# A change to a kernel

A Trainium2 kernel in Tile. Each change is traced through the code before it is run; then its result is given, and at the end why.

## The inputs

From the reference program:

~~~python
D_MODEL = 1024
BATCH = 1
SEQ = 512
DEPTH = 2
N_MIXERS = 2
N_A = (DEPTH + 1) // 2
N_B = DEPTH // 2
MLA_HEADS = 16
MLA_Q_RANK = 512
MLA_KV_RANK = 256
MLA_NOPE = 64
MLA_ROPE = 32
MLA_V = 64
MLA_IN = MLA_Q_RANK + MLA_KV_RANK + MLA_ROPE
DSA_HEADS = 16
DSA_KV_HEADS = 4
DSA_GROUP = DSA_HEADS // DSA_KV_HEADS
DSA_HEAD_DIM = 64
IDX_HEADS = 8
IDX_DIM = 64
TOPK_MAX = 256
DSA_IN = (DSA_HEADS * DSA_HEAD_DIM + 2 * DSA_KV_HEADS * DSA_HEAD_DIM
          + IDX_HEADS * IDX_DIM + IDX_DIM + IDX_HEADS)
MEM_LEN = 256
XA_HEADS = 4
XA_HEAD_DIM = D_MODEL // XA_HEADS
FFN_HIDDEN = -(-8 * D_MODEL // (3 * 256)) * 256
REL_BUCKETS = 32
REL_MAX_DIST = 128
Q_BLOCK = 128
ROPE_BASE = 10000.0
LN_EPS = 1e-5
RMS_EPS = 1e-6
ALPHA = (2 * DEPTH) ** 0.25
BETA = (8 * DEPTH) ** -0.25
kernel_name = "hybrid_mla_dsa_deepnorm_block"
gather_rows = jax.vmap(lambda table, idx: table[idx])
_drawn_inputs = setup_inputs
def setup_inputs(seed: int = 0) -> dict:
    key = jax.random.key(seed)
    ks = jax.random.split(key, 24)
    f32 = jnp.float32
    def w(k, shape, fan_in, scale=1.0):
        return jax.random.normal(k, shape, f32) * (fan_in ** -0.5) * scale
    x = jax.random.normal(ks[0], (BATCH, SEQ, D_MODEL), f32)
    mem = jax.random.normal(ks[1], (BATCH, MEM_LEN, D_MODEL), f32)
    offset = jax.random.randint(ks[2], (BATCH, 1), 0, 1024, dtype=jnp.int32)
    positions = (offset + jnp.arange(SEQ, dtype=jnp.int32)[None, :]).astype(jnp.int32)
    rel_bias = jax.random.normal(ks[3], (REL_BUCKETS, DSA_HEADS), f32) * 0.5
    return {
        "x": x,
        "mem": mem,
        "positions": positions,
        "rel_bias": rel_bias,
        "mla_w_in": w(ks[4], (N_A, D_MODEL, MLA_IN), D_MODEL),
        "mla_q_norm": 1.0 + 0.01 * jax.random.normal(ks[5], (N_A, MLA_Q_RANK), f32),
        "mla_w_uq": w(ks[6], (N_A, MLA_Q_RANK, MLA_HEADS * (MLA_NOPE + MLA_ROPE)), MLA_Q_RANK),
        "mla_kv_norm": 1.0 + 0.01 * jax.random.normal(ks[7], (N_A, MLA_KV_RANK), f32),
        "mla_w_ukv": w(ks[8], (N_A, MLA_KV_RANK, MLA_HEADS * (MLA_NOPE + MLA_V)), MLA_KV_RANK),
        "mla_w_o": w(ks[9], (N_A, MLA_HEADS * MLA_V, D_MODEL), MLA_HEADS * MLA_V, BETA),
        "dsa_w_in": w(ks[10], (N_B, D_MODEL, DSA_IN), D_MODEL),
        "dsa_w_o": w(ks[11], (N_B, DSA_HEADS * DSA_HEAD_DIM, D_MODEL), DSA_HEADS * DSA_HEAD_DIM, BETA),
        "xa_w_q": w(ks[12], (DEPTH, D_MODEL, D_MODEL), D_MODEL),
        "xa_w_kv": w(ks[13], (DEPTH, D_MODEL, 2 * D_MODEL), D_MODEL),
        "xa_w_o": w(ks[14], (DEPTH, D_MODEL, D_MODEL), D_MODEL, BETA),
        "ffn_w_in": w(ks[15], (DEPTH, D_MODEL, 2 * FFN_HIDDEN), D_MODEL),
        "ffn_w_down": w(ks[16], (DEPTH, FFN_HIDDEN, D_MODEL), FFN_HIDDEN, BETA),
        "ln_g": 1.0 + 0.01 * jax.random.normal(ks[17], (DEPTH, 3, D_MODEL), f32),
        "ln_b": 0.01 * jax.random.normal(ks[18], (DEPTH, 3, D_MODEL), f32),
    }
def setup_inputs(seed=0):
    import zlib
    import numpy as np
    out = dict(_drawn_inputs(seed))
    spreads = {}
    factors = {'mla_q_norm': 8.0, 'mla_kv_norm': 8.0}
    for name, (base, spread) in spreads.items():
        noise = np.random.default_rng([zlib.crc32(name.encode()), seed]).standard_normal(out[name].shape)
        drawn = base * np.exp(spread * noise) if base else spread * noise
        out[name] = __import__('jax').numpy.asarray(drawn.astype(out[name].dtype))
    for name, factor in factors.items():
        out[name] = (out[name] * factor).astype(out[name].dtype)
    return out
~~~

## The kernel

This version passes the check below. Parts that the changes do not touch are left out, as marked.

~~~python
import math
from contextlib import ExitStack
import numpy as np
import concourse.bass as bass
import concourse.tile as tile
from concourse import mybir
from concourse.masks import make_identity
from concourse._compat import with_exitstack
F32 = mybir.dt.float32
FR = mybir.dt.float32r
I32 = mybir.dt.int32
AF = mybir.ActivationFunctionType
ALU = mybir.AluOpType
AX = mybir.AxisListType
PSUM = bass.MemoryType.PSUM
DRAM = bass.MemoryType.DRAM
P = 128
S = 512
D = 1024
NT = S // P
NK = D // P
MEM = 256
FFN = 2816
NJ = FFN // P
FFN_GROUPS = ((0, 4), (4, 8), (8, 12), (12, 16), (16, 22))
NG = len(FFN_GROUPS) - 1
FS = FFN_GROUPS[NG][0] * P
ALPHA = 4.0 ** 0.25
LN_EPS = 1e-5
RMS_EPS = 1e-6
BIG = 2.0 ** 100
TOPK = 128
GW = 640
WARM = 8
INV_FREQ = [1.0, 0.5623413324356079, 0.3162277638912201, 0.17782793939113617,
# ... lines 36 to 38 left out
BUCKET_LO = [0, 1, 2, 3, 4, 5, 6, 7, 8, 9, 10, 11, 12, 13, 14, 15, 16, 19, 21, 24, 27, 31, 35, 40,
# ... lines 40 to 48 left out
    lo = np.array(BUCKET_LO, np.float32)
    hi = np.concatenate([lo[1:], [np.float32(3e38)]])
    lo[0] = -3e38
# ... lines 52 to 54 left out
    oh = ((d[None] >= lo[:, None]) & (d[None] < hi[:, None])).astype(np.float32)
    return c, oh
@with_exitstack
def tile_hybrid_mla_dsa_deepnorm_block(ctx: ExitStack, tc: tile.TileContext, A: dict, out: bass.AP):
    nc = tc.nc
    cp = ctx.enter_context(tc.tile_pool(name="cp", bufs=1))
    wp = ctx.enter_context(tc.tile_pool(name="wp", bufs=5))
    tp = ctx.enter_context(tc.tile_pool(name="tp", bufs=2))
    pp = ctx.enter_context(tc.tile_pool(name="pp", bufs=4, space=PSUM))
    dp = ctx.enter_context(tc.tile_pool(name="dp", bufs=1, space=DRAM))
    uid = [0]
    def nm(s):
        uid[0] += 1
        return f"{s}_{uid[0]}"
    def t2(dt=F32, shape=(P, 512)):
        return tp.tile(list(shape), dt, tag="t2", name=nm("t2"), bufs=37)
    def t8(dt=FR, shape=(P, 4, 512)):
        return tp.tile(list(shape), dt, tag="t8", name=nm("t8"), bufs=9)
    def small(n=1):
        return tp.tile([P, n], F32, tag="sm", name=nm("sm"), bufs=32)
    def bank(tag, shape=(P, 512)):
        return pp.tile(list(shape), F32, tag=tag, name=nm("ps"))
    def split(h, l, src, eng=None):
        nc.scalar.copy(h, src)
        (eng or nc.vector).tensor_tensor(l, src, h.bitcast(F32), op=ALU.subtract)
    def split_pe(h, l, ps):
        nc.scalar.copy(h, ps)
        nc.tensor.matmul(ps, identn, h, start=False, stop=True, skip_group_check=True)
        nc.scalar.copy(l, ps)
    def chunk(src, shape, eng=None):
        n = int(np.prod(shape[1:]))
        raw = wp.tile([P, 1024], F32, tag="raw", name=nm("raw"), bufs=4)
        nc.sync.dma_start(raw[:, :n], src)
        h = wp.tile([P, 1024], FR, tag="wh", name=nm("wh"))
        l = wp.tile([P, 1024], FR, tag="wl", name=nm("wl"))
        split(h[:, :n], l[:, :n], raw[:, :n], eng)
        if len(shape) == 2:
            return h[:, :n], l[:, :n]
        k = shape[1]
        return (h[:, :n].rearrange("p (k m) -> p k m", k=k), l[:, :n].rearrange("p (k m) -> p k m", k=k))
    def mm3(ps, st, mv, start, stop, more=False):
        nc.tensor.matmul(ps, st[0], mv[0], start=start, stop=False, skip_group_check=more)
        nc.tensor.matmul(ps, st[0], mv[1], start=False, stop=False, skip_group_check=more)
        nc.tensor.matmul(ps, st[1], mv[0], start=False, stop=stop, skip_group_check=more)
    ident = cp.tile([P, P], F32, name="ident")
    make_identity(nc, ident)
    warm = pp.tile([P, 512], F32, tag="b", name="warm")
    for _ in range(WARM):
        nc.tensor.matmul(warm[:, 0:P], ident, ident, start=True, stop=True)
    identr = cp.tile([P, P], FR, name="identr")
    nc.vector.tensor_copy(identr, ident)
    identn = cp.tile([P, P], FR, name="identn")
# ... lines 107 to 111 left out
    cst = cp.tile([P, 8], F32, name="cst")
    mhalf = cp.tile([P, 1], F32, name="mhalf")
    nc.gpsimd.memset(mhalf, -0.5)
    X = [None, None]
    def x_of(tt):
        return X[tt // 2][:, tt % 2]
    def load_x(src):
        for i in range(2):
            X[i] = t8(F32, (P, 2, D))
            nc.sync.dma_start(X[i], src[2 * P * i:2 * P * i + 2 * P, :].rearrange("(t p) d -> p t d", p=P))
    xsp = dp.tile([S, D], F32, name="xsp")
    scr = dp.tile([5, 16, P, GW], F32, name="scr")
    vscr = dp.tile([16, GW], F32, name="vscr")
    flag = cp.tile([1, 1], I32, name="flag")
    ones = cp.tile([P, 1], F32, name="ones")
    nc.gpsimd.memset(ones, 1.0)
    def hi_lo(src, rows, cols):
        res = []
        for op, arg in ((ALU.arith_shift_right, 16), (ALU.bitwise_and, 0xFFFF)):
            i_ = t2(I32)
            f_ = t2()
            nc.vector.tensor_scalar(i_[:rows, :cols], src, arg, None, op0=op)
            nc.vector.tensor_copy(f_[:rows, :cols], i_[:rows, :cols])
            res.append(f_)
        return res
    raw_x = [t8(F32) for _ in range(2)]
    raw_w = [wp.tile([P, 4, 256], F32, tag="raw", name=nm("raw"), bufs=4) for _ in range(2)]
# ... lines 139 to 147 left out
    NR, NC = 73, 7
    def general_bias():
# ... lines 150 to 170 left out
        with tc.If(r != 0):
            pk_, pq_ = t2(I32), tp.tile([P, NT], I32, tag="sm", name=nm("sm"), bufs=32)
# ... lines 173 to 216 left out
        for oh, (lo, hi) in zip(ohs, cols):
            nc.sync.dma_start(oh[0:32, 0:hi - lo], A["onehot"][:, lo:hi])
        yield
        for oh, (lo, hi) in zip(ohs, cols):
# ... lines 221 to 226 left out
    def bias_rows(h):
        dst = scr[0, h]
        nc.sync.dma_start(bass.AP(tensor=dst.tensor, offset=dst.offset, ap=[[GW + 1, P], [1, GW - 1]]),
                          vscr[h:h + 1, 0:GW - 1].broadcast_to((P, GW - 1)))
    def rstd_of(var, scale, eps):
        a = small()
        nc.gpsimd.tensor_scalar(a, var, scale, eps, op0=ALU.mult, op1=ALU.add)
        b = small()
        nc.gpsimd.tensor_tensor(b, a, mhalf, op=ALU.pow)
        return b
    def k_of(tiles, k):
        h, l = tiles[k // 4]
        return h[:, k % 4], l[:, k % 4]
    def load_ln(i, j):
        gb = t8(F32, (P, 2, D))
        nc.sync.dma_start(gb[:, 0], A["ln_g"][i, j:j + 1].broadcast_to((P, D)))
        nc.sync.dma_start(gb[:, 1], A["ln_b"][i, j:j + 1].broadcast_to((P, D)))
        return gb
    LASTS = (((0, 512), (512, 1024)), ((0, 704), (704, 1024)))
    TAIL = ((0, 256), (256, 512))
    class Norm:
        def __init__(self, gb, last=False, spill=False):
            self.gb, self.last, self.spill = gb, last, spill
            self.stats = {}
            self.XT = None if last else [(t8(), t8()) for _ in range(2)]
        def stat(self, tt, n, c0=0, c1=512):
            if tt not in self.stats:
                self.stats[tt] = small(24)
                self.ns = {**getattr(self, "ns", {}), tt: 0}
            i = self.ns[tt]
            self.ns[tt] += 1
            nc.vector.bn_stats(self.stats[tt][:, 6 * i:6 * i + 6], x_of(tt)[:, 512 * n + c0:512 * n + c1])
        def finish(self, tt):
# ... lines 260 to 288 left out
            if self.spill:
                nc.sync.dma_start(xsp[P * tt:P * tt + P, :], x_of(tt))
    def residual(ps, tt, n, first, c0=0, c1=512):
        x = x_of(tt)[:, 512 * n + c0:512 * n + c1]
        ps = ps[:, c0:c1]
        if first:
            nc.vector.scalar_tensor_tensor(x, x, ALPHA, ps, op0=ALU.mult, op1=ALU.add)
        else:
            nc.vector.tensor_tensor(x, x, ps, op=ALU.add)
    def out_proj(src, w, kc, norm, first):
        nk = 2 * kc
        for n in range(2):
            ws = [chunk(w(n, c), (P, 2, 512)) for c in range(kc)] if n else None
            if n == 0:
                ps = [bank("b") for _ in range(NT)]
                for c in range(kc):
                    wh, wl = chunk(w(n, c), (P, 2, 512))
                    for i in range(2):
                        k = 2 * c + i
                        sh, sl = src(k)
                        for tt in range(NT):
                            ts_ = slice(P * tt, P * tt + P)
                            mm3(ps[tt], (sh[:, ts_], sl[:, ts_]), (wh[:, i], wl[:, i]), k == 0, k == nk - 1)
                for tt in range(NT):
                    residual(ps[tt], tt, n, first)
                    if norm:
                        norm.stat(tt, n)
            else:
                for tt in range(NT):
                    ts_ = slice(P * tt, P * tt + P)
                    parts = TAIL if norm.last and tt == NT - 1 else ((0, 512),)
                    for c0, c1 in parts:
                        p1 = bank("b")
                        for k in range(nk):
                            sh, sl = src(k)
                            wh, wl = ws[k // 2]
                            mm3(p1[:, c0:c1], (sh[:, ts_], sl[:, ts_]), (wh[:, k % 2, c0:c1], wl[:, k % 2, c0:c1]), k == 0, k == nk - 1)
                        if tt and c0 == 0:
                            norm.finish(tt - 1)
                        residual(p1, tt, n, first, c0, c1)
                        norm.stat(tt, n, c0, c1)
                norm.finish(NT - 1)
    HALVES = ((0, 256), (256, 512))
    def proj(ps, w, XT, cols):
        for k in range(NK):
            xh, xl = k_of(XT, k)
            mm3(ps[:, cols[0]:cols[1]], (w[0][:, k], w[1][:, k]),
                (xh[:, cols[0]:cols[1]], xl[:, cols[0]:cols[1]]), k == 0, k == NK - 1)
    def proj_tiles(ws, XT, halves):
        pss = [bank("a") for _ in ws]
        if halves:
            for cols in HALVES:
                for ps, w in zip(pss, ws):
                    proj(ps, w, XT, cols)
        else:
            for ps, w in zip(pss, ws):
                proj(ps, w, XT, (0, 512))
        return pss
    class Softmax:
        def __init__(self, parts):
            self.parts = parts
            self.nb, self.sm = small(4), small(4)
        def exp(self, i, src, scale, in1=None):
            Sx, nb = self.parts[i], self.nb[:, i:i + 1]
            if in1 is not None:
                nc.vector.tensor_tensor_reduce(out=Sx, in0=src, in1=in1, op0=ALU.add, op1=ALU.min,
                                               scale=-scale, scalar=3e38, accum_out=nb)
                src, scale = Sx, -1.0
            else:
                nc.vector.tensor_reduce(nb, src, axis=AX.X, op=ALU.max)
                nc.vector.tensor_scalar(nb, nb, -scale, None, op0=ALU.mult)
            nc.scalar.activation(Sx, src, AF.Exp, bias=nb, scale=scale, accum_out=self.sm[:, i:i + 1])
        def bcast(self, dst):
            rc = small(4)
            nc.vector.reciprocal(rc, self.sm)
            nc.gpsimd.tensor_copy(dst, rc.unsqueeze(2).broadcast_to((P, 4, 64)))
            return self.parts
        def normalise(self):
            rc = small(4)
            nc.vector.reciprocal(rc, self.sm)
            for i, Sx in enumerate(self.parts):
                nc.vector.tensor_scalar(Sx, Sx, rc[:, i:i + 1], None, op0=ALU.mult)
            return self.parts
    def ts_of(tt):
        return slice(P * tt, P * tt + P)
    XT = [(t8(), t8()) for _ in range(2)]
# ... lines 375 to 377 left out
    def trig():
# ... lines 379 to 384 left out
        for _ in range(2):
# ... lines 386 to 390 left out
        MAGIC = 1.5 * 2.0 ** 23
# ... lines 392 to 410 left out
    TK, T0, T1 = t2(), t2(), t2()
# ... lines 412 to 414 left out
    for c in range(4):
        h, l = XT[c // 2]
        rx, rw = raw_x[c // 2], raw_w[c // 2]
        if c % 2 == 0:
            wh = wp.tile([P, 4, 256], FR, tag="wh", name=nm("wh"))
            wl = wp.tile([P, 4, 256], FR, tag="wl", name=nm("wl"))
        step = 1 if c == 0 else 2
# ... lines 422 to 443 left out
    steps = trig()
    def rms_t(ps, n, tt, g, dst):
        jk = t2()
        ss = small()
        nc.scalar.activation(jk[:, :n], ps[:, :n], AF.Square, accum_out=ss)
        rs = rstd_of(ss, 1.0 / n, RMS_EPS)
        cn = t2()
        nc.vector.scalar_tensor_tensor(cn[:, :n], ps[:, :n], rs, g, op0=ALU.mult, op1=ALU.mult)
        pt = bank("b", (P, 4, P))
        for k in range(n // P):
            nc.tensor.transpose(pt[:, k], cn[:, P * k:P * k + P], ident)
        ts_ = slice(P * tt, P * tt + P)
        split(dst[0][:, :, ts_], dst[1][:, :, ts_], pt[:, 0:n // P])
    MSC = 96.0 ** -0.5
    wts = {}
    V = {}
    OF = {}
# ... lines 461 to 469 left out
        ts_ = slice(P * kt, P * kt + P)
# ... lines 471 to 476 left out
        ps = bank("a")
# ... lines 478 to 506 left out
        pr, e = h // 2, h % 2
# ... lines 508 to 524 left out
        nc.vector.tensor_tensor(tq, pq, (T0, T1)[e], op=ALU.mult)
# ... lines 526 to 528 left out
    def mla_scores(h, q):
# ... lines 530 to 533 left out
        for qt in range(NT):
            n = P * (qt + 1)
            N = max(n, 256)
# ... lines 537 to 541 left out
    def mla_t(h, sx):
        pr, e = h // 2, h % 2
        if e == 0:
            OF[pr] = t2(), t2(F32, (P, 4, 2, 64))
        of, rb = OF[pr]
        Ss = sx.bcast(rb[:, :, e])
        PT = []
# ... lines 549 to 562 left out
        pr, e = h // 2, h % 2
        of, rb = OF[pr]
# ... lines 565 to 591 left out
    for h in range(16):
        PT = mla_t(h, Ss.pop(h))
# ... lines 594 to 606 left out
    def load_mem():
        m = []
        for c in range(2):
            raw = wp.tile([P, 4, 256], F32, tag="raw", name=nm("raw"), bufs=4)
            nc.sync.dma_start(raw, A["memT"][c])
            for i in range(2):
                h, l = t2(FR, (P, 2, 256)), t2(FR, (P, 2, 256))
                split(h, l, raw[:, 2 * i:2 * i + 2])
                m += [(h[:, 0], l[:, 0]), (h[:, 1], l[:, 1])]
        return m
    def xa_kv(i, hd, m):
        pk = bank("a", (P, 2, 256))
        for dt in range(2):
            wh, wl = chunk(A["xa_k"][i, 2 * hd + dt], (P, NK, P))
            for k in range(NK):
                mm3(pk[:, dt], (wh[:, k], wl[:, k]), m[k], k == 0, k == NK - 1)
        Kt = (t2(FR, (P, 2, 256)), t2(FR, (P, 2, 256)))
        split(Kt[0], Kt[1], pk)
        ws = [chunk(A["xa_v"][i, hd, c], (P, 4, 256)) for c in range(2)]
        pv = bank("a", (P, 2, 256))
        for mt in range(2):
            for k in range(NK):
                ms = slice(P * mt, P * mt + P)
                w = ws[k // 4]
                mm3(pv[:, mt], (m[k][0][:, ms], m[k][1][:, ms]), (w[0][:, k % 4], w[1][:, k % 4]), k == 0, k == NK - 1)
        Vt = (t2(FR, (P, 2, 256)), t2(FR, (P, 2, 256)))
        split(Vt[0], Vt[1], pv)
        return Kt, Vt
    def cross(i, XT, m, kv0):
        OT = []
        kvs = {0: kv0}
        def q_proj(hd):
            ws = [chunk(A["xa_q"][i, 2 * hd + dt], (P, NK, P)) for dt in range(2)]
            pq = proj_tiles(ws, XT, hd == 0)
            Q = []
            for dt in range(2):
                q = (t2(FR), t2(FR))
                split(q[0], q[1], pq[dt])
                Q.append(q)
            return Q
        def scores(hd, Q):
            Kt = kvs[hd][0]
            Sp = [t2(), t2()]
            sx = Softmax([Sp[qt // 2][:, 256 * (qt % 2):256 * (qt % 2) + 256] for qt in range(NT)])
            for qt in range(NT):
                ps = bank("b")
                ts_ = slice(P * qt, P * qt + P)
                for dt in range(2):
                    mm3(ps[:, 0:256], (Q[dt][0][:, ts_], Q[dt][1][:, ts_]), (Kt[0][:, dt], Kt[1][:, dt]), dt == 0, dt == 1)
                sx.exp(qt, ps[:, 0:256], 1.0 / 16.0)
            return sx
        def pv(hd, sx):
            Ss = sx.normalise()
            Vt = kvs[hd][1]
            PT = []
            for mb in range(2):
                pt = bank("a")
                for qt in range(NT):
                    nc.tensor.transpose(pt[:, P * qt:P * qt + P], Ss[qt][:, P * mb:P * mb + P], ident)
                p_ = (t2(FR), t2(FR))
                split(p_[0], p_[1], pt)
                PT.append(p_)
            for dt in range(2):
                po = bank("a")
                ds_ = slice(P * dt, P * dt + P)
                for mb in range(2):
                    mm3(po, (Vt[0][:, mb, ds_], Vt[1][:, mb, ds_]), PT[mb], mb == 0, mb == 1)
                o = (t2(FR), t2(FR))
                split(o[0], o[1], po)
                OT.append(o)
        Q = q_proj(0)
        for hd in range(4):
            Ss = scores(hd, Q)
            if hd < 3:
                Q = q_proj(hd + 1)
                kvs[hd + 1] = xa_kv(i, hd + 1, m)
            pv(hd, Ss)
        return OT
    def sp_operands(e, o):
        lo, hi = slice(0, 256), slice(256, 512)
        s12, s34 = t2(), t2()
        g = nc.gpsimd
        a11, oh, ol = t2(FR), t2(FR), t2(FR)
        split(a11[:, lo], a11[:, hi], e[:, lo])
        split(oh, ol, o)
        g.tensor_tensor(s12[:, lo], e[:, hi], o[:, hi], op=ALU.add)
        g.tensor_tensor(s12[:, hi], s12[:, lo], e[:, lo], op=ALU.subtract)
        g.tensor_tensor(s34[:, lo], e[:, lo], e[:, hi], op=ALU.subtract)
        g.tensor_tensor(s34[:, hi], o[:, lo], s12[:, hi], op=ALU.subtract)
        s12h, s12l, s34h, s34l = t2(FR), t2(FR), t2(FR), t2(FR)
        split(s12h, s12l, s12)
        split(s34h, s34l, s34)
        return {"A11": (a11[:, lo], a11[:, hi]), "A12": (oh[:, lo], ol[:, lo]), "A22": (oh[:, hi], ol[:, hi]),
                "S1": (s12h[:, lo], s12l[:, lo]), "S2": (s12h[:, hi], s12l[:, hi]),
                "S3": (s34h[:, lo], s34l[:, lo]), "S4": (s34h[:, hi], s34l[:, hi])}
    def sp_weights(src):
        r1, r2, r3 = t8(F32), t8(F32), t8(F32)
        nc.sync.dma_start(r1, src[:, 0:4])
        nc.sync.dma_start(r2, src[:, 4:8])
        def half(r, i):
            return r[:, 2 * i:2 * i + 2].rearrange("p a b -> p (a b)")
        B11, B12, B22, B21, T2, T3 = half(r1, 0), half(r1, 1), half(r2, 0), half(r2, 1), half(r3, 0), half(r3, 1)
        g = nc.gpsimd
        g.tensor_tensor(T3, B22, B12, op=ALU.subtract)
        g.tensor_tensor(B12, B12, B11, op=ALU.subtract)
        g.tensor_tensor(T2, B22, B12, op=ALU.subtract)
        return {"B11": B11, "T1": B12, "B22": B22, "B21": B21, "T2": T2, "T3": T3}
    def sp_steps(pairs, W, touched):
        c1, c2 = [bank("b"), bank("b")], [bank("b"), bank("b")]
        def radd(ps, tt, n):
            x = x_of(tt)[:, 512 * n:512 * n + 512]
            if (tt, n) in touched:
                nc.vector.tensor_tensor(x, x, ps, op=ALU.add)
            else:
                nc.vector.scalar_tensor_tensor(x, x, ALPHA, ps, op0=ALU.mult, op1=ALU.add)
                touched.add((tt, n))
        prods = (("A11", "B11", c1, True, (0, 0)), ("A12", "B21", c2, True, (0, 0)),
                 ("S2", "T2", c1, False, (0, 1)), ("S1", "T1", c2, True, (2, 1)),
                 ("S4", "B22", c2, False, (0, 1)), ("S3", "T3", c1, False, (2, 1)),
                 ("A22", "T4", c1, False, (2, 0)))
        for op, wn, ps, start, (t0, n) in prods:
            h = wp.tile([P, 1024], FR, tag="wh", name=nm("wh"))
            l = wp.tile([P, 1024], FR, tag="wl", name=nm("wl"))
            split(h, l, W[wn])
            if wn == "B21":
                nc.gpsimd.tensor_tensor(W["B21"], W["B21"], W["T2"], op=ALU.subtract)
                W["T4"] = W["B21"]
            yield
            for t in range(2):
                ts_ = slice(P * t, P * t + P)
                for i, pr in enumerate(pairs):
                    cs = slice(512 * i, 512 * i + 512)
                    mm3(ps[t], (pr[op][0][:, ts_], pr[op][1][:, ts_]), (h[:, cs], l[:, cs]),
                        start and i == 0, i == len(pairs) - 1, not start)
                radd(ps[t], t0 + t, n)
            yield
    def up_operands(XT):
        (b1h, b1l), (b2h, b2l) = XT
        lo, hi = slice(0, 256), slice(256, 512)
        ops = {"B11": [(b1h[:, k, lo], b1l[:, k, lo]) for k in range(4)],
               "B21": [(b2h[:, k, lo], b2l[:, k, lo]) for k in range(4)],
               "B22": [(b2h[:, k, hi], b2l[:, k, hi]) for k in range(4)],
               "T1": [], "T2": [], "T3": [], "T4": []}
        g = nc.gpsimd
        for kp in range(2):
            c1, c2 = slice(256 * kp, 256 * kp + 256), slice(512 + 256 * kp, 768 + 256 * kp)
            q = {n: t2(F32, (P, 2, 256)) for n in ("T1", "T2", "T3", "T4")}
            g.tensor_tensor(q["T1"], X[1][:, :, c1], X[0][:, :, c1], op=ALU.subtract)
            g.tensor_tensor(q["T3"], X[1][:, :, c2], X[1][:, :, c1], op=ALU.subtract)
            g.tensor_tensor(q["T2"], X[1][:, :, c2], q["T1"], op=ALU.subtract)
            g.tensor_tensor(q["T4"], X[0][:, :, c2], q["T2"], op=ALU.subtract)
            for n in ("T3", "T2", "T4", "T1"):
                pt = bank("b", (P, 2, 2, P))
                for k in range(2):
                    for tt in range(2):
                        nc.tensor.transpose(pt[:, k, tt], q[n][:, tt, P * k:P * k + P], ident)
                pt = pt.rearrange("p k t n -> p k (t n)")
                if n == "T1":
                    h, l = b1h[:, 2 * kp:2 * kp + 2, hi], b1l[:, 2 * kp:2 * kp + 2, hi]
                else:
                    h, l = t2(FR, (P, 2, 256)), t2(FR, (P, 2, 256))
                split(h, l, pt)
                ops[n] += [(h[:, k], l[:, k]) for k in range(2)]
        return ops
    def up_weights(src, W):
        r1, r2 = (wp.tile([P, 1024], F32, tag="raw", name=nm("raw"), bufs=4) for _ in range(2))
        lo, hi = slice(0, 512), slice(512, 1024)
        nc.sync.dma_start(r2, src[1])
        nc.sync.dma_start(r1, src[0])
        g = nc.gpsimd
        def km(a, c):
            return a[:, c].rearrange("p (k m) -> p k m", k=4)
        def both(r, names):
            h = wp.tile([P, 1024], FR, tag="wh", name=nm("wh"))
            l = wp.tile([P, 1024], FR, tag="wl", name=nm("wl"))
            split(h, l, r)
            for n, c in zip(names, (lo, hi)):
                W[n] = km(h, c), km(l, c)
        h, l = t2(FR), t2(FR)
        split(h, l, r2[:, hi])
        W["A22"] = km(h, lo), km(l, lo)
        g.tensor_tensor(r2[:, hi], r1[:, lo], r2[:, hi], op=ALU.add)
        g.tensor_tensor(r1[:, lo], r2[:, lo], r1[:, lo], op=ALU.subtract)
        yield
        both(r2, ("A11", "S1"))
        g.tensor_tensor(r2[:, lo], r2[:, hi], r2[:, lo], op=ALU.subtract)
        g.tensor_tensor(r2[:, hi], r1[:, hi], r2[:, lo], op=ALU.subtract)
        yield
        both(r2, ("S2", "S4"))
        yield
        both(r1, ("S3", "A12"))
        yield
    def up_block(W, prep, ops, steps):
        next(prep, None)
        pa, pc = bank("a"), bank("a")
        lo, hi = slice(0, 256), slice(256, 512)
        a, b, c = pa[:, lo], pc[:, hi], pc[:, lo]
        def prod(ps, w, x, start):
            for k in range(4):
                mm3(ps, (W[w][0][:, k], W[w][1][:, k]), ops[x][k], start and k == 0, k == 3, True)
        sg, t = t2(), t2()
        prod(a, "A11", "B11", True)
        nc.scalar.copy(sg[:, lo], a)
        prod(c, "S1", "T1", True)
        nc.scalar.copy(t[:, hi], c)
        next(steps, None)
        next(prep, None)
        prod(a, "S2", "T2", False)
        nc.scalar.copy(t[:, lo], a)
        prod(c, "S4", "B22", False)
        nc.vector.tensor_tensor(sg[:, hi], c, t[:, lo], op=ALU.add)
        next(steps, None)
        next(prep, None)
        prod(a, "S3", "T3", False)
        nc.vector.tensor_tensor(t[:, hi], a, t[:, hi], op=ALU.add)
        prod(b, "A12", "B21", True)
        nc.vector.tensor_tensor(sg[:, lo], b, sg[:, lo], op=ALU.add)
        next(steps, None)
        next(prep, None)
        nc.scalar.activation(sg, sg, AF.Silu)
        prod(a, "A22", "T4", False)
        nc.vector.tensor_tensor(sg[:, hi], t[:, hi], sg[:, hi], op=ALU.mult)
        nc.vector.tensor_tensor(sg[:, lo], a, sg[:, lo], op=ALU.mult)
        next(steps, None)
        return sg
    def ffn(i, XT, norm_of, between=None):
        touched = set()
        steps = iter(())
        def gate(pg, pu):
            sg = t2()
            nc.scalar.activation(sg, pg, AF.Silu)
            nc.vector.tensor_tensor(sg, pu, sg, op=ALU.mult)
            return sg
        def ahead(j):
            W = {}
            return W, up_weights(A["ffn_in"][i, j], W) if j < NJ else iter(())
        H = []
        for gi, (j0, j1) in enumerate(FFN_GROUPS):
            last = gi == len(FFN_GROUPS) - 1
            if between:
                next(between, None)
            pairs = []
            if not last:
                W = sp_weights(A["ffn_dg"][i, gi])
            for j in range(j0, j1, 2):
                if j == 0:
                    pss = proj_tiles([chunk(A["ffn_in"][i, jj, gu], (P, NK, P)) for jj in (j, j + 1) for gu in range(2)],
                                     XT, True)
                    W2, prep = ahead(2)
                    ops = up_operands(XT)
                    eo = [gate(pss[2 * jj], pss[2 * jj + 1]) for jj in range(2)]
                else:
                    eo = []
                    for jj in (j, j + 1):
                        now, (W2, prep) = (W2, prep), ahead(jj + 1)
                        for _ in now[1]:
                            pass
                        eo.append(up_block(now[0], prep, ops, steps))
                if last:
                    for sg in eo:
                        hh = (t2(FR), t2(FR))
                        split(hh[0], hh[1], sg)
                        H.append(hh)
                else:
                    pairs.append(sp_operands(*eo))
            if not last:
                steps = sp_steps(pairs, W, touched)
        norm = norm_of()
        out_proj(lambda k: H[k], lambda n, c: A["ffn_dl"][i, n, c], len(H) // 2, norm, False)
        return norm
    mem = load_mem()
    norm = Norm(load_ln(0, 0))
    out_proj(lambda k: OTs[k], lambda n, c: A["mla_o"][n, c], 4, norm, True)
    kv0 = xa_kv(0, 0, mem)
    OT = cross(0, norm.XT, mem, kv0)
    norm = Norm(load_ln(0, 1))
    out_proj(lambda k: OT[k], lambda n, c: A["xa_o"][0, n, c], 4, norm, True)
    norm = ffn(0, norm.XT, lambda: Norm(load_ln(0, 2), spill=True), general_bias())
    r = nc.values_load(flag[0:1, 0:1], engines=(mybir.EngineType.SP,), min_val=0, max_val=1)
    XT = norm.XT
    def stack_q(ps, QA, QB):
        nc.scalar.copy(QA[0:64], ps[0:64])
        nc.scalar.copy(QB[64:128], ps[64:128])
        nc.vector.tensor_tensor(QA[64:128], ps[0:64], QA[0:64].bitcast(F32), op=ALU.subtract)
        nc.vector.tensor_tensor(QB[0:64], ps[64:128], QB[64:128].bitcast(F32), op=ALU.subtract)
    def stack_q_pool(ps, QA, QB):
        f = t2()
        nc.scalar.copy(f, ps)
        nc.scalar.copy(QA[0:64], ps[0:64])
        nc.scalar.copy(QB[64:128], ps[64:128])
        nc.gpsimd.tensor_tensor(QA[64:128], f[0:64], QA[0:64].bitcast(F32), op=ALU.subtract)
        nc.gpsimd.tensor_tensor(QB[0:64], f[64:128], QB[64:128].bitcast(F32), op=ALU.subtract)
    wvs = [chunk(A["w_vi"][:, 264 * k0:264 * k1], (P, k1 - k0, 264)) for k0, k1 in ((0, 3), (3, 6), (6, 8))]
    VD = t8(FR, (P, 4, 4, P))
    wi = cp.tile([P, NT, 8], F32, name="wi")
    for tt in range(NT):
        pv = bank("a")
        ts_ = slice(P * tt, P * tt + P)
        for k in range(NK):
            xh, xl = k_of(XT, k)
            w = wvs[k // 3]
            mm3(pv[:, 0:264], (xh[:, ts_], xl[:, ts_]), (w[0][:, k % 3], w[1][:, k % 3]), k == 0, k == NK - 1)
        pv4 = pv[:, 0:256].rearrange("p (g d) -> p g d", g=4)
        split(VD[:, tt, :, 0:64], VD[:, tt, :, 64:128], pv4)
        nc.vector.tensor_scalar(wi[:, tt], pv[:, 256:264], 8.0 ** -0.5, None, op0=ALU.mult)
    (pk,) = proj_tiles([chunk(A["w_ki"], (P, NK, P))], XT, False)
    KIA, KIB = t2(FR), t2(FR)
    split(KIA, KIB, pk)
    masks = [None] + [t2() for _ in range(1, NT)]
    for j in range(4):
        (pq,) = proj_tiles([chunk(A["w_qi"][j], (P, NK, P))], XT, False)
        qi = (t2(FR), t2(FR))
        stack_q(pq, qi[0], qi[1])
        for qt in range(1, NT):
            n = P * (qt + 1)
            ts_ = slice(P * qt, P * qt + P)
            acc = masks[qt]
            for e in range(2):
# ... lines 925 to 942 left out
    MK = t8()
    nc.vector.tensor_copy(MK[:, 0, 0:256], mk0f[:, 0:256])
    masks[0] = MK[:, 0]
    def topk(qt, its):
        n = P * (qt + 1)
        acc = masks[qt]
        for it in its:
            m8 = tp.tile([P, 8], F32, tag="m8", name=nm("m8"), bufs=4)
            nc.vector.max(out=m8, in_=acc[:, :n])
            nc.vector.match_replace(out=acc[:, :n], in_to_replace=m8, in_values=acc[:, :n], imm_value=-3e38)
        if its[-1] < TOPK // 8 - 1:
            return
        mk = MK[:, qt]
        nc.vector.tensor_scalar(mk[:, :n], acc[:, :n], -2e38, -BIG, op0=ALU.is_gt, op1=ALU.mult)
        masks[qt] = mk
    todo = [(qt, [i]) for qt in range(1, NT) for i in range(TOPK // 8)]
    NTK, NTI = 5, 1
    KA, KB = [], []
    for j in range(2):
        for _ in range(2):
# ... lines 963 to 975 left out
    Q = []
    for j in range(8):
        for _ in range(min(NTK, len(todo))):
# ... lines 979 to 989 left out
    def dsa_scores(qt, g):
        n = P * (qt + 1)
        N = max(n, 256)
        ts_ = slice(P * qt, P * qt + P)
# ... lines 994 to 1005 left out
    def dsa_t(qt, g, sx):
        rb = t2(F32, (P, 4, 64))
        Ss = sx.bcast(rb)
        PT = []
# ... lines 1010 to 1020 left out
    def dsa_pv(qt, g, rb, PT):
        ts_ = slice(P * qt, P * qt + P)
# ... lines 1023 to 1028 left out
        OF = t2(F32, (P, 2, P))
# ... lines 1030 to 1041 left out
    LA = 12
    Ss, PT = {}, {}
    def run_s(i):
        if i < 16:
            Ss[i] = dsa_scores(*items[i])
    def run_t(i):
        PT[i] = dsa_t(*items[i], Ss.pop(i))
# ... lines 1049 to 1057 left out
        for _ in range(NTI):
# ... lines 1059 to 1065 left out
    OT = cross(1, norm.XT, mem, kv0)
# ... lines 1067 to 1069 left out
def _fm(w):
    k, m = w.shape
    return w.reshape(k // P, P, m // P, P).transpose(2, 1, 0, 3).reshape(m // P, P, k)
def _tm(w, kk, n):
    k, m = w.shape
    return w.reshape(k // (P * kk), kk, P, m // n, n).transpose(3, 0, 2, 1, 4).reshape(m // n, k // (P * kk), P, kk * n)
def _quarters(w):
    w = w.reshape(NG, 2, 2, P, 2, 512)
    q = [w[:, :, a, :, b].transpose(0, 2, 1, 3) for a, b in ((0, 0), (0, 1), (1, 1), (1, 0))]
    return np.concatenate(q, 2)
def layout(inputs):
    I = {k: np.asarray(v) for k, v in inputs.items()}
# ... lines 1082 to 1127 left out
def kernel(**inputs):
# ... lines 1129 to 1133 left out
    A = {k: nc.dram_tensor(f"in_{k}_dram", v.shape, mybir.dt.from_np(v.dtype), kind="ExternalInput").ap()
         for k, v in f.items()}
    out = nc.dram_tensor("out_0_dram", (S, D), F32, kind="ExternalOutput").ap()
# ... lines 1137 to 1141 left out
~~~

## The check

Each version is built for the chip and then run in the instruction-level simulator with its race detector on. The run must end, and the outputs must be finite and agree with the reference within bounds. A version can fail by a data race, a semaphore race, a deadlock, NaN or inf, wrong values, a read of memory that it has not written, or a refusal by the build. The simulator fills memory that was never written with NaN and refuses most reads of bytes that still belong to an earlier tile. Tile gives a tile its slot at its first write; tiles of one tag take their slots in the order in which the code first writes them, while other ready work may be reordered; a deadlock over slots is found when the kernel is built.

## Change 1, to the kernel above

~~~diff
--- before.py
+++ after.py
@@ -682,23 +682,33 @@
                 kvs[hd + 1] = xa_kv(i, hd + 1, m)
             pv(hd, Ss)
         return OT
-    def sp_operands(e, o):
+    def sp_operands(e, o, ops):
         lo, hi = slice(0, 256), slice(256, 512)
-        s12, s34 = t2(), t2()
         g = nc.gpsimd
         a11, oh, ol = t2(FR), t2(FR), t2(FR)
         split(a11[:, lo], a11[:, hi], e[:, lo])
         split(oh, ol, o)
+        ops.update(A11=(a11[:, lo], a11[:, hi]), A12=(oh[:, lo], ol[:, lo]), A22=(oh[:, hi], ol[:, hi]))
+        yield
+        s12, s34 = t2(), t2()
         g.tensor_tensor(s12[:, lo], e[:, hi], o[:, hi], op=ALU.add)
         g.tensor_tensor(s12[:, hi], s12[:, lo], e[:, lo], op=ALU.subtract)
         g.tensor_tensor(s34[:, lo], e[:, lo], e[:, hi], op=ALU.subtract)
         g.tensor_tensor(s34[:, hi], o[:, lo], s12[:, hi], op=ALU.subtract)
+        yield
         s12h, s12l, s34h, s34l = t2(FR), t2(FR), t2(FR), t2(FR)
         split(s12h, s12l, s12)
         split(s34h, s34l, s34)
-        return {"A11": (a11[:, lo], a11[:, hi]), "A12": (oh[:, lo], ol[:, lo]), "A22": (oh[:, hi], ol[:, hi]),
-                "S1": (s12h[:, lo], s12l[:, lo]), "S2": (s12h[:, hi], s12l[:, hi]),
-                "S3": (s34h[:, lo], s34l[:, lo]), "S4": (s34h[:, hi], s34l[:, hi])}
+        ops.update(S1=(s12h[:, lo], s12l[:, lo]), S2=(s12h[:, hi], s12l[:, hi]),
+                   S3=(s34h[:, lo], s34l[:, lo]), S4=(s34h[:, hi], s34l[:, hi]))
+        yield
+    def h_operands(sgs):
+        for sg in sgs:
+            hh = (t2(FR), t2(FR))
+            split(hh[0], hh[1], sg)
+            H_of[0].append(hh)
+        yield
+    H_of = [None]
     def sp_weights(src):
         r1, r2, r3 = t8(F32), t8(F32), t8(F32)
         nc.sync.dma_start(r1, src[:, 0:4])
@@ -706,13 +716,19 @@
         def half(r, i):
             return r[:, 2 * i:2 * i + 2].rearrange("p a b -> p (a b)")
         B11, B12, B22, B21, T2, T3 = half(r1, 0), half(r1, 1), half(r2, 0), half(r2, 1), half(r3, 0), half(r3, 1)
-        g = nc.gpsimd
-        g.tensor_tensor(T3, B22, B12, op=ALU.subtract)
-        g.tensor_tensor(B12, B12, B11, op=ALU.subtract)
-        g.tensor_tensor(T2, B22, B12, op=ALU.subtract)
-        return {"B11": B11, "T1": B12, "B22": B22, "B21": B21, "T2": T2, "T3": T3}
+        def sums():
+            g = nc.gpsimd
+            g.tensor_tensor(T3, B22, B12, op=ALU.subtract)
+            yield
+            g.tensor_tensor(B12, B12, B11, op=ALU.subtract)
+            yield
+            g.tensor_tensor(T2, B22, B12, op=ALU.subtract)
+            yield
+            g.tensor_tensor(B21, B21, T2, op=ALU.subtract)
+            yield
+        return {"B11": B11, "T1": B12, "B22": B22, "B21": B21, "T2": T2, "T3": T3, "T4": B21}, sums()
     def sp_steps(pairs, W, touched):
-        c1, c2 = [bank("b"), bank("b")], [bank("b"), bank("b")]
+        cs_ = {}
         def radd(ps, tt, n):
             x = x_of(tt)[:, 512 * n:512 * n + 512]
             if (tt, n) in touched:
@@ -720,26 +736,29 @@
             else:
                 nc.vector.scalar_tensor_tensor(x, x, ALPHA, ps, op0=ALU.mult, op1=ALU.add)
                 touched.add((tt, n))
-        prods = (("A11", "B11", c1, True, (0, 0)), ("A12", "B21", c2, True, (0, 0)),
-                 ("S2", "T2", c1, False, (0, 1)), ("S1", "T1", c2, True, (2, 1)),
-                 ("S4", "B22", c2, False, (0, 1)), ("S3", "T3", c1, False, (2, 1)),
-                 ("A22", "T4", c1, False, (2, 0)))
-        for op, wn, ps, start, (t0, n) in prods:
-            h = wp.tile([P, 1024], FR, tag="wh", name=nm("wh"))
-            l = wp.tile([P, 1024], FR, tag="wl", name=nm("wl"))
-            split(h, l, W[wn])
-            if wn == "B21":
-                nc.gpsimd.tensor_tensor(W["B21"], W["B21"], W["T2"], op=ALU.subtract)
-                W["T4"] = W["B21"]
-            yield
-            for t in range(2):
-                ts_ = slice(P * t, P * t + P)
-                for i, pr in enumerate(pairs):
-                    cs = slice(512 * i, 512 * i + 512)
-                    mm3(ps[t], (pr[op][0][:, ts_], pr[op][1][:, ts_]), (h[:, cs], l[:, cs]),
-                        start and i == 0, i == len(pairs) - 1, not start)
-                radd(ps[t], t0 + t, n)
-            yield
+        def step(op, wn, c, start, t0, n):
+            hl = []
+            def weights():
+                h = wp.tile([P, 1024], FR, tag="wh", name=nm("wh"))
+                l = wp.tile([P, 1024], FR, tag="wl", name=nm("wl"))
+                split(h, l, W[wn])
+                hl.append((h, l))
+            def product():
+                if not cs_:
+                    cs_.update({q: [bank("b"), bank("b")] for q in (1, 2)})
+                h, l = hl[0]
+                for t in range(2):
+                    ts_ = slice(P * t, P * t + P)
+                    for i, pr in enumerate(pairs):
+                        cs = slice(512 * i, 512 * i + 512)
+                        mm3(cs_[c][t], (pr[op][0][:, ts_], pr[op][1][:, ts_]), (h[:, cs], l[:, cs]),
+                            start and i == 0, i == len(pairs) - 1, not start)
+                    radd(cs_[c][t], t0 + t, n)
+            return weights, product
+        return [step(*a) for a in (("A11", "B11", 1, True, 0, 0), ("A12", "B21", 2, True, 0, 0),
+                                   ("S2", "T2", 1, False, 0, 1), ("S1", "T1", 2, True, 2, 1),
+                                   ("S4", "B22", 2, False, 0, 1), ("S3", "T3", 1, False, 2, 1),
+                                   ("A22", "T4", 1, False, 2, 0))]
     def up_operands(XT):
         (b1h, b1l), (b2h, b2l) = XT
         lo, hi = slice(0, 256), slice(256, 512)
@@ -768,11 +787,14 @@
                 split(h, l, pt)
                 ops[n] += [(h[:, k], l[:, k]) for k in range(2)]
         return ops
-    def up_weights(src, W):
+    def up_loads(src):
         r1, r2 = (wp.tile([P, 1024], F32, tag="raw", name=nm("raw"), bufs=4) for _ in range(2))
-        lo, hi = slice(0, 512), slice(512, 1024)
         nc.sync.dma_start(r2, src[1])
         nc.sync.dma_start(r1, src[0])
+        return r1, r2
+    def up_weights(raws, W):
+        r1, r2 = raws
+        lo, hi = slice(0, 512), slice(512, 1024)
         g = nc.gpsimd
         def km(a, c):
             return a[:, c].rearrange("p (k m) -> p k m", k=4)
@@ -789,6 +811,7 @@
         g.tensor_tensor(r1[:, lo], r2[:, lo], r1[:, lo], op=ALU.subtract)
         yield
         both(r2, ("A11", "S1"))
+        yield
         g.tensor_tensor(r2[:, lo], r2[:, hi], r2[:, lo], op=ALU.subtract)
         g.tensor_tensor(r2[:, hi], r1[:, hi], r2[:, lo], op=ALU.subtract)
         yield
@@ -796,42 +819,10 @@
         yield
         both(r1, ("S3", "A12"))
         yield
-    def up_block(W, prep, ops, steps):
-        next(prep, None)
-        pa, pc = bank("a"), bank("a")
-        lo, hi = slice(0, 256), slice(256, 512)
-        a, b, c = pa[:, lo], pc[:, hi], pc[:, lo]
-        def prod(ps, w, x, start):
-            for k in range(4):
-                mm3(ps, (W[w][0][:, k], W[w][1][:, k]), ops[x][k], start and k == 0, k == 3, True)
-        sg, t = t2(), t2()
-        prod(a, "A11", "B11", True)
-        nc.scalar.copy(sg[:, lo], a)
-        prod(c, "S1", "T1", True)
-        nc.scalar.copy(t[:, hi], c)
-        next(steps, None)
-        next(prep, None)
-        prod(a, "S2", "T2", False)
-        nc.scalar.copy(t[:, lo], a)
-        prod(c, "S4", "B22", False)
-        nc.vector.tensor_tensor(sg[:, hi], c, t[:, lo], op=ALU.add)
-        next(steps, None)
-        next(prep, None)
-        prod(a, "S3", "T3", False)
-        nc.vector.tensor_tensor(t[:, hi], a, t[:, hi], op=ALU.add)
-        prod(b, "A12", "B21", True)
-        nc.vector.tensor_tensor(sg[:, lo], b, sg[:, lo], op=ALU.add)
-        next(steps, None)
-        next(prep, None)
-        nc.scalar.activation(sg, sg, AF.Silu)
-        prod(a, "A22", "T4", False)
-        nc.vector.tensor_tensor(sg[:, hi], t[:, hi], sg[:, hi], op=ALU.mult)
-        nc.vector.tensor_tensor(sg[:, lo], a, sg[:, lo], op=ALU.mult)
-        next(steps, None)
-        return sg
     def ffn(i, XT, norm_of, between=None):
         touched = set()
-        steps = iter(())
+        H_of[0] = []
+        lo, hi = slice(0, 256), slice(256, 512)
         def gate(pg, pu):
             sg = t2()
             nc.scalar.activation(sg, pg, AF.Silu)
@@ -839,38 +830,95 @@
             return sg
         def ahead(j):
             W = {}
-            return W, up_weights(A["ffn_in"][i, j], W) if j < NJ else iter(())
-        H = []
-        for gi, (j0, j1) in enumerate(FFN_GROUPS):
-            last = gi == len(FFN_GROUPS) - 1
-            if between:
-                next(between, None)
-            pairs = []
-            if not last:
-                W = sp_weights(A["ffn_dg"][i, gi])
-            for j in range(j0, j1, 2):
-                if j == 0:
-                    pss = proj_tiles([chunk(A["ffn_in"][i, jj, gu], (P, NK, P)) for jj in (j, j + 1) for gu in range(2)],
-                                     XT, True)
-                    W2, prep = ahead(2)
-                    ops = up_operands(XT)
-                    eo = [gate(pss[2 * jj], pss[2 * jj + 1]) for jj in range(2)]
-                else:
-                    eo = []
-                    for jj in (j, j + 1):
-                        now, (W2, prep) = (W2, prep), ahead(jj + 1)
-                        for _ in now[1]:
-                            pass
-                        eo.append(up_block(now[0], prep, ops, steps))
-                if last:
-                    for sg in eo:
-                        hh = (t2(FR), t2(FR))
-                        split(hh[0], hh[1], sg)
-                        H.append(hh)
-                else:
-                    pairs.append(sp_operands(*eo))
-            if not last:
-                steps = sp_steps(pairs, W, touched)
+            return (W, up_weights(raws.pop(j), W)) if j < NJ else (W, iter(()))
+        raws = {}
+        pss = proj_tiles([chunk(A["ffn_in"][i, jj, gu], (P, NK, P)) for jj in (0, 1) for gu in range(2)], XT, True)
+        for j in (2, 3):
+            raws[j] = up_loads(A["ffn_in"][i, j])
+        ops = up_operands(XT)
+        eo = [gate(pss[2 * jj], pss[2 * jj + 1]) for jj in range(2)]
+        W, prep = ahead(2)
+        for _ in prep:
+            pass
+        group = {j0: gi for gi, (j0, j1) in enumerate(FFN_GROUPS)}
+        queue, ready, pairs, post, sums = [], [], [], iter(()), iter(())
+        pairs = [{}]
+        post = sp_operands(*eo, pairs[0])
+        Wd, dsums = sp_weights(A["ffn_dg"][i, 0])
+        eo = []
+        ordered = ExitStack()
+        ordered.enter_context(tc.manual_schedule(engines={mybir.EngineType.PE, mybir.EngineType.DVE,
+                                                          mybir.EngineType.Activation, mybir.EngineType.Pool}))
+        def weights():
+            if queue:
+                w, p = queue.pop(0)
+                w()
+                ready.append(p)
+        def product():
+            if ready:
+                ready.pop(0)()
+        for j in range(2, NJ):
+            first = False
+            if j in group:
+                gi, first = group[j], True
+                if between:
+                    next(between, None)
+                queue += sp_steps(pairs, Wd, touched)
+                sums, pairs = dsums, []
+                if gi < NG:
+                    Wd, dsums = sp_weights(A["ffn_dg"][i, gi])
+            if j + 2 < NJ:
+                raws[j + 2] = up_loads(A["ffn_in"][i, j + 2])
+            Wn, prep = ahead(j + 1)
+            pa, pc = bank("a"), bank("a")
+            a, b, c = pa[:, lo], pc[:, hi], pc[:, lo]
+            def prod(ps, w, x, start):
+                for k in range(4):
+                    mm3(ps, (W[w][0][:, k], W[w][1][:, k]), ops[x][k], start and k == 0, k == 3, True)
+            sg, t = t2(), t2()
+            next(prep, None)
+            next(sums, None)
+            prod(a, "A11", "B11", True)
+            nc.scalar.copy(sg[:, lo], a)
+            weights()
+            prod(c, "S1", "T1", True)
+            nc.scalar.copy(t[:, hi], c)
+            next(prep, None)
+            prod(a, "S2", "T2", False)
+            nc.scalar.copy(t[:, lo], a)
+            prod(c, "S4", "B22", False)
+            nc.vector.tensor_tensor(sg[:, hi], c, t[:, lo], op=ALU.add)
+            next(prep, None)
+            weights()
+            next(post, None)
+            product()
+            next(post, None)
+            if first:
+                next(sums, None)
+                next(sums, None)
+            prod(a, "S3", "T3", False)
+            nc.vector.tensor_tensor(t[:, hi], a, t[:, hi], op=ALU.add)
+            prod(b, "A12", "B21", True)
+            nc.vector.tensor_tensor(sg[:, lo], b, sg[:, lo], op=ALU.add)
+            next(prep, None)
+            nc.scalar.activation(sg, sg, AF.Silu)
+            prod(a, "A22", "T4", False)
+            nc.vector.tensor_tensor(sg[:, hi], t[:, hi], sg[:, hi], op=ALU.mult)
+            nc.vector.tensor_tensor(sg[:, lo], a, sg[:, lo], op=ALU.mult)
+            next(post, None)
+            product()
+            next(prep, None)
+            eo.append(sg)
+            W = Wn
+            if j >= FFN_GROUPS[NG][0]:
+                post, eo = h_operands(eo), []
+            elif j % 2:
+                pairs.append({})
+                post, eo = sp_operands(*eo, pairs[-1]), []
+        for _ in post:
+            pass
+        ordered.close()
+        H = H_of[0]
         norm = norm_of()
         out_proj(lambda k: H[k], lambda n, c: A["ffn_dl"][i, n, c], len(H) // 2, norm, False)
         return norm
~~~

### Trace

1. The diff, hunk by hunk.
 - `sp_operands` becomes a three-yield generator that fills a dict. It uses the same `t2` tiles, but later.
 - `h_operands` and `H_of` hold the last group's splits (`t2`).
 - `sp_weights` still makes three `t8` tiles `r1, r2, r3` and two DMAs. Its Pool subtractions move into the generator `sums()`, and the B21 subtraction joins them.
 - `sp_steps` returns seven (weights, product) pairs: `wh`/`wl` tiles and four `b` banks made at the first product.
 - `up_loads` takes the `raw` DMAs out of `up_weights`, which gains one yield.
 - `up_block` is inlined into `ffn`, which runs j = 2..21 under `tc.manual_schedule` for PE, DVE, Activation and Pool.

2. `sp_operands` order. The dict for blocks 2 and 3 is created at j=3 and its generator advances in block 4: `next(post, None)`, `product()`, `next(post, None)`, then a third `next(post, None)` and `product()`. The first product there is A11/B11, which reads `pr["A11"]`. The first advance writes it just before, by `ops.update(A11=...`. The second product reads A12, from the same update. S2 and S1 wait until block 5, after the third advance. Each key exists before it is read.

3. Step weights. Block 4 calls `weights()` twice: splits of B11, then B21. Block 5 does T2 and T1, block 6 B22 and T3, block 7 T4. Seven steps fit in the eight calls before j=8.
 Is B21 overwritten before its split? `sums()` advances once at the head of block 4 (T3), twice under `if first:` (T1, T2), and once at the head of block 5 (T4 over B21). B21's split was emitted in block 4, and Tile keeps the WAR. T2 exists before block 5 splits it. The arithmetic equals the old one: T3 = B22-B12, T1 = B12-B11, T2 = B22-T1, T4 = B21-T2.

4. Up products. `up_weights` now has five yields, and each block has five `next(prep, None)`. The new yield only separates `both(r2, ("A11", "S1"))` from the two in-place subtractions. All five pieces are emitted before `W = Wn`. For j=21, `ahead(22)` gives an empty iterator. For j=2 the prep is drained before the loop. The product order and start flags match the removed `up_block`, including A12 into `b` with start after S4's `c` in the same bank has already been read. `c` is read by `sg[:, hi], c` before that start.

5. `raw`, four slots. Before the loop, j=2 and 3 take four. Block 2 loads j=4 into the two released by j=2's drained prep. Block j loads j+2 while j+1's pair is consumed. At j=20 and 21 nothing is loaded. This closes at `if j + 2 < NJ`.

6. `wh`/`wl`, five slots. Entering a block, the three pairs of W are live. The first `weights()` takes a fourth, and the second prep advance takes a fifth (A11/S1 of j+1). The second `weights()` needs one back: the block's own A11/S1 pair, whose last reader `prod(c, "S1", "T1", True)` is already emitted. The fourth prep advance takes the pair of the first product or of S2/S4, both already read. This closes.

7. PSUM. `pa, pc` use two of the four `a` banks per block. `cs_` uses four `b` banks from the first product of a group. The previous group's seventh product is emitted in block 7, before block 8 makes new ones. `up_operands` uses `b` banks before any of them. This closes.

8. `t8`, nine slots: `def t8` has `bufs=9`. Live through the whole loop are `X[0]` and `X[1]` (read and written by `radd`) and the four tiles of `norm.XT`. All four serve `ops`: b1h, b1l, b2h and b2l back B11, T1, B21 and B22, which every block up to 21 reads. That is six, leaving three. The gain and bias tile of the previous norm is finished, and the next one comes only at `norm_of()`.

9. First writes of `t8` in code order. Before the loop, `sp_weights(A["ffn_dg"][i, 0])` emits `nc.sync.dma_start(r1, ...)` and the same for `r2`: r1(0) and r2(0) are slots 7 and 8. r3(0) has no write yet, because `T2` and `T3` are its two halves and `g.tensor_tensor(T3, ...)` sits inside `sums()`. In blocks 2 and 3 `sums` is still `iter(())`, so nothing writes r3(0).
 At j=4: `sums, pairs = dsums, []`, then `Wd, dsums = sp_weights(A["ffn_dg"][i, gi])` with gi=1. This emits the DMAs of r1(1) and r2(1). Only after that does `next(sums, None)` emit the T3 subtraction, the first write of r3(0).
 The order is therefore r1(0), r2(0), r1(1), r2(1), r3(0).

10. Can that order be served? r1(1) takes the ninth slot. r2(1) needs a release, and r3(0) comes after it. The candidates:
 - r1(0) holds B11 and T1. Its last reader is the T1 split of block 5. T1 is written by `g.tensor_tensor(B12, B12, B11, ...)`, which follows the T3 subtraction on Pool; Pool is in the manually ordered set. T3 also reads the old B12, so T1 must follow it by data as well. T3 waits for r3(0)'s slot.
 - r2(0) holds B22 and B21, read by T3, T2 and T4. It is blocked the same way.
 - r1(1) is read only by group 1's Pool subtractions and steps, from j=8 on, after group 0's steps.
 - The X and XT tiles are read by later blocks, behind block 4's Pool, Activation and PE instructions.
 So r2(1) waits for r1(0) or r2(0), these wait for T3, T3 waits for r3(0), and r3(0) waits behind r2(1). Even if r3(0) could pass r2(1), r1(1) already holds the ninth slot.

11. Was this so before? The old `sp_weights` wrote T3 in the same call as the two DMAs, so r1, r2, r3 of one group came consecutively and filled exactly 9 slots; the next group's r1 waited for a release that needed no new `t8`. The deferral breaks this.
 Could the SP DMAs simply be issued later? SP is outside the manual set and other ready work may move, but first writes within a tag keep code order, so r3(0) cannot go first.

12. Remaining place: `next(between, None)` now runs four times in the first ffn call instead of five. `general_bias` is partly left out, so whether a fifth advance mattered cannot be judged.

13. Weighing: the arithmetic, `wh`, `raw` and bank traces close. The `t8` cycle at j=4 of the first ffn call holds on every schedule that respects first-write order, and it is met while the kernel is built. The forecast is a slot deadlock. The remaining doubt is whether six other `t8` tiles are truly live, and steps 8 and 10 show their later readers.

Verdict before the run: it deadlocks (chance of passing: 5 in 100).

### Result

The version deadlocked.

~~~text
DeadlockException: Deadlock detected!
Tile t8_1093_5103 (needed by I-5106, InstDMACopy from kernel.py::715) is waiting for a slot of tag 't8' of pool 'tp' (bufs=9); all of that tag's slots are held by t8_1052_4832, t8_1053_4833, t8_1092_5102, t8_656_2520, t8_657_2522, t8_934_4126, t8_935_4127, t8_936_4128, t8_937_4129.
Tile raw_1127_5293 (needed by I-5294, InstDMACopy from kernel.py::792) is waiting for a slot of tag 'raw' of pool 'wp' (bufs=4); all of that tag's slots are held by raw_1078_4981, raw_1079_4982, raw_1095_5107, raw_1096_5108.
If the tiles on a line above must be live at the same time, raise bufs= for their tag or give some of them another tag.
  line 1185, in kernel: with tile.TileContext(nc) as tc:
~~~

## Trying a fix

Steps 9 and 10 found it: `t8_1093_5103` is r2(1); `t8_1092_5102` is r1(1), `t8_1052_4832` and `t8_1053_4833` are r1(0) and r2(0). The `raw` line follows from stalled Pool. T3 must precede the next group's loads; step 12's lost `between` advance is restored too.

~~~diff
--- before.py
+++ after.py
@@ -832,4 +832,6 @@
             W = {}
             return (W, up_weights(raws.pop(j), W)) if j < NJ else (W, iter(()))
+        if between:
+            next(between, None)
         raws = {}
         pss = proj_tiles([chunk(A["ffn_in"][i, jj, gu], (P, NK, P)) for jj in (0, 1) for gu in range(2)], XT, True)
@@ -866,4 +868,5 @@
                 queue += sp_steps(pairs, Wd, touched)
                 sums, pairs = dsums, []
+                next(sums, None)
                 if gi < NG:
                     Wd, dsums = sp_weights(A["ffn_dg"][i, gi])
~~~

r3 of each group is now first written before the next group's `t8` loads, so the three tiles fill the nine slots and leave through blocks 5 to 7. T4 moves into block 4, but still after the B21 split is emitted. The restored `between` advance gives `general_bias` its five calls and keeps its tiles as long as before. The risk is a hidden `t2` shortage: the printed tiles peak near 33 of 37, and the left-out bias tiles come on top. Chance of passing: 80 in 100.

The patched version passed the check.

The run confirms that the slot deadlock is gone and the outputs pass; the patched version was not run on a chip. The patch cures the fault for the check. It gives up some spreading of the Pool subtractions: T4 now comes in block 4. Calling `sp_weights` after the block's `next(sums, None)` would also put T3 before the next group's loads. The `between` hunk was not tested alone, and its need rests on left-out lines.

## Why change 1 failed

The deciding rule, that tiles of one tag get their slots in the order of their first writes, comes from the statement of the check; the nine comes from `bufs=9`. Before the change, T3, the first write of r3, stood in the same call as both DMAs, so no tile of the next group could come between.

On a chip. The build stops while the instructions are being ordered, so no program exists and nothing reaches a chip.

The trace in hindsight. Steps 9 and 10 decided it, and both hold. The doubt in step 13, whether six other tiles are live, is settled by the message, whose holders count as 2 + 4 + 2 + 1 = 9. Step 12 rested on the partly left-out `general_bias`; the patched version restores the fifth advance. Step 5's count stands, since the raw line follows from the stall.

To carry over. When a change defers the first write of one tile in a fully used tag, list the tag's first writes in code order across the next group's allocations, and check that no tile needed to release a slot comes behind one that waits for that release.
